# A change to a kernel

A Trainium2 kernel in raw Bass. Each change is traced through the code before it is run; then its result is given, and at the end why.

## The inputs

From the reference program:

~~~python
D_MODEL = 1024
BATCH = 1
SEQ = 512
DEPTH = 2
DEC_BATCH = 1
DEC_SEQ = 256
PAST_LEN = 128
GRID_W = 64
HEAD_DIM = 64
ROPE_THETA = 10000.0
NORM_EPS = 1e-6
Q_BLOCK = 128
A_Q_HEADS = 4
A_KV_HEADS = 2
CONV_CH = 256
CONV_WIDTH = 31
C_Q_HEADS = 4
C_KV_HEADS = 2
WINDOW = 128
GLA_HEADS = 4
GLA_DK = 64
GLA_DV = 64
GLA_RANK = 16
GLA_TAU = 16.0
GLA_CHUNK = 64
N_BRANCH = 4
BRANCH_W = 256
N_EXPERTS = 16
EXPERT_FF = 1024
EC_CAPACITY = 2
PLE_DIM = 256
A_COLS = (A_Q_HEADS + 2 * A_KV_HEADS) * HEAD_DIM
B_COLS = 2 * CONV_CH
C_COLS = (C_Q_HEADS + 2 * C_KV_HEADS) * HEAD_DIM
D_COLS = GLA_HEADS * (2 * GLA_DK + 2 * GLA_DV) + 2 * GLA_RANK
G_COLS = N_BRANCH * D_MODEL
IN_COLS = A_COLS + B_COLS + C_COLS + D_COLS + G_COLS
kernel_name = 'hybrid_parallel_encoder_ec_moe'
F32 = jnp.float32
~~~

The reference program's inputs, by name, type and shape:

~~~text
x_prompt: float32 [1, 512, 1024]
x_sample: float32 [1, 256, 1024]
p_prompt: float32 [2, 1, 512, 256]
p_sample: float32 [2, 1, 256, 256]
norm_mix: float32 [2, 1024]
w_in: float32 [2, 1024, 6688]
qk_norm: float32 [2, 2, 64]
sink_logit: float32 [2, 4]
conv_dw: float32 [2, 31, 256]
conv_dw_b: float32 [2, 256]
conv_ln_g: float32 [2, 256]
conv_ln_b: float32 [2, 256]
gla_w2: float32 [2, 2, 16, 256]
gla_b2: float32 [2, 2, 256]
gla_norm: float32 [2, 64]
w_branch: float32 [2, 4, 256, 1024]
w_out: float32 [2, 1024, 1024]
norm_ffn: float32 [2, 1024]
w_router: float32 [2, 1024, 16]
w_gate_e: float32 [2, 16, 1024, 1024]
w_up_e: float32 [2, 16, 1024, 1024]
w_down_e: float32 [2, 16, 1024, 1024]
norm_ple: float32 [2, 1024]
w_ple_gate: float32 [2, 1024, 1024]
w_ple_proj: float32 [2, 256, 1024]
norm_final: float32 [1024]
~~~

## The kernel

This version passes the check below. Parts that the changes do not touch are left out, as marked.

~~~python
from contextlib import ExitStack
import concourse.bass as bass
from concourse import mybir
import numpy as np
F32 = mybir.dt.float32
F32R = mybir.dt.float32r
I32 = mybir.dt.int32
U32 = mybir.dt.uint32
ALU = mybir.AluOpType
ACT = mybir.ActivationFunctionType
AX = mybir.AxisListType
DEPTH, D, SEQ, DEC = 2, 1024, 512, 256
TOK = SEQ + DEC
NT = TOK // 128
GROUPS = [(0, SEQ // 128), (SEQ // 128, NT)]
TILE_GROUP = [GROUPS[0]] * (SEQ // 128) + [GROUPS[1]] * (DEC // 128)
KT = D // 128
HD = 64
EPS = 1e-6
UC = 2592
IN_COLS = UC + 4 * D
NCH = 6
CW = UC // NCH
NB = 4
NE, CAPP, CAPS = 16, 2 * SEQ // 16, 2 * DEC // 16
CAP = CAPP + CAPS
# ... lines 27 to 32 left out
QA, KA, VA, UB, UG, QC, KC, VC, QD, KD, VD, RD, ZL = (
    0, 256, 384, 512, 768, 1024, 1280, 1408, 1536, 1792, 2048, 2304, 2560)
ES = 24
S_W, S_G, S_O, S_E = 0, 4 * NCH, 4 * NCH + 8, 4 * NCH + 16
S_P = S_E + ES * NE
SPL = S_P + 16
R_W, R_G, R_O, R_E, R_P = 0, 3, 4, 5, 5 + 16
# ... lines 40 to 48 stand in the diff
TPL = T_N2 + 12
C_O, C_P, CPL = 6, 8, 12
AA_P, AAPL = 36, 48
AD_P, ADPL = 12, 24
K_ID = 0
# ... lines 54 to 60 left out
def shape_constants():
# ... lines 62 to 92 left out
    sp = np.concatenate([-ts, ts], 1)
# ... lines 94 to 96 left out
def build(nc, x_p, x_s, p_p, p_s, norm_mix, w_in, qk_norm, sink, conv_w, conv_b, ln_g, ln_b, gla_w2, gla_b2,
# ... lines 98 to 100 left out
    with ctx:
# ... lines 102 to 106 left out
        g_d = nc.dram_tensor("gate_logits", [NF, 128, TOK], F32).ap()
        h2_d = nc.dram_tensor("h2_rows", [TOK, D], F32).ap()
        cst = sb("cst", [128, K_N])
        ident = cst[:, K_ID:K_ID + 128]
# ... lines 111 to 117 left out
        w2b = sb("w2b", [33, 512])
# ... lines 119 to 127 left out
        rqk = sb("rqk", [128, NT, 6])
        bns = sb("bns", [128, NT, 6])
        bnv = sb("bnv", [128, NT, 2])
        oss = sb("oss", [128, NT, 4])
        eps1, eps64 = sb("eps1", [128, 1]), sb("eps64", [128, 1])
# ... lines 133 to 143 left out
        raw = [at(f"raw{i}", [128, 1024], R0 + i * 4096) for i in range(RAW)]
# ... lines 145 to 158 left out
        ublk = u[:, :, 0:2048].rearrange("p t (b h n) -> p t b h n", h=2, n=256)
        urblk = ur[:, :, 0:2048].rearrange("p t (b h n) -> p t b h n", h=2, n=256)
        gates0 = at("gates0", [128, NB, NT, 128], M0 + 4 * 8192)
        gates = (gates0, u[:, :, 2048:2560].rearrange("p t (i n) -> p i t n", n=128))
# ... lines 163 to 192 left out
        def mix(name, shape, dt=F32):
            n = 4
            for v in shape[1:]:
                n *= v
            off = m_at[0]
            m_at[0] = (off + n + 31) // 32 * 32
            assert m_at[0] <= M0 + MIX, name
            return at(name, shape, off, dt)
# ... lines 201 to 208 left out
        s1 = mix("s1", [128, 384])
        s2 = mix("s2", [128, 384])
        s3 = mix("s3", [128, 384])
# ... lines 212 to 220 left out
        rA = mix("rA", [128, 2, 6, 2, HD])
# ... lines 222 to 236 left out
        def qk_bank(kind):
            b = 2 * (kind == "C")
            return (PS[:, b, :].rearrange("p (h n) -> p h n", n=128),
                    PS[:, b + 1, 0:256].rearrange("p (g n) -> p g n", n=128))
        m_at[0] = M0
# ... lines 242 to 252 stand in the diff
        s_hi = sem("s_hi")
        s_lo = sem("s_lo")
# ... lines 255 to 261 left out
        s_ssq, s_rqk = sem("s_ssq"), sem("s_rqk")
        s_bn, s_bnr = sem("s_bn"), sem("s_bnr")
        s_oss, s_or = sem("s_oss"), sem("s_or")
        s_xn = sem("s_xn")
        s_tp = sem("s_tp")
        s_thi = sem("s_thi")
        s_tlo = sem("s_tlo")
        s_acc = sem("s_acc")
        s_ea = sem("s_ea")
# ... lines 271 to 286 left out
        s_zs = sem("s_zs")
        s_zr = sem("s_zr")
# ... lines 289 to 295 left out
        s_g = [sem(f"s_g{i}") for i in range(11)]
        s_scan = sem("s_scan")
        s_h = [sem(f"s_h{i}") for i in range(10)]
        s_od = sem("s_od")
        s_fraw = [sem(f"s_fraw{i}") for i in range(FRAW)]
        s_fhi = sem("s_fhi")
        s_flo = sem("s_flo")
        s_fused = sem("s_fused")
        s_fev = sem("s_fev")
        s_fout = [sem(f"s_fout{i}") for i in range(2)]
        s_gl = [[sem(f"s_gl{n}_{i}") for i in range(NB)] for n in range(2)]
# ... lines 307 to 309 left out
        s_ga1, s_ga2 = sem("s_ga1"), sem("s_ga2")
        s_mg = sem("s_mg")
# ... lines 312 to 330 left out
        w_br_f = w_branch.rearrange("l b k n -> (l b k) n")
# ... lines 332 to 338 left out
        def cols(tile, nk, n):
            return tile[:, 0:nk * n].rearrange("p (k n) -> p k n", n=n)
# ... lines 341 to 346 stand in the diff
            return (s_ptA, l * 24 + m + 1) if m < 24 else (s_ptC, l * 24 + m - 24 + 1)
        def wait_alone(eng, sem_, value):
            value = eng.to_reg(value)
            eng.wait_ge(s_cst, 16)
            eng.wait_ge(sem_, value)
# ... lines 352 to 357 left out
        def _(sp):
            sp.dma_start(cst[:], consts).then_inc(s_cst, 16)
# ... lines 360 to 363 left out
            def load(step, j, src, r0, nk, c0, n):
                sp.wait_ge(s_lo, step + 1)
                fetch(j % RAW, src, r0, nk, c0, n)
            for t in range(2):
                sp.wait_ge(s_xin[t], 16)
            for l in range(DEPTH):
# ... lines 370 to 373 left out
                def load_gate(f):
                    if f < FRAW:
                        sp.wait_ge(s_lo, l * SPL + (S_G + RAW))
                    else:
                        sp.wait_ge(s_flo, l * NF + (f - FRAW + 1))
# ... lines 379 to 409 stand in the diff
                def expert(e, s):
                    if s < 16:
                        fetch(s, (wg_f, wu_f)[s // 4 % 2], l * (NE * D) + e * D + s % 4 * 256, 2, s // 8 * 512, 512)
# ... lines 413 to 415 left out
                for s in range(ES):
                    if s < RAW:
                        sp.wait_ge(s_lo, l * SPL + (S_E + s + 1))
                    elif s < RAW + 12:
                        sp.wait_ge(s_rt, l + 1)
                    expert(0, s)
                with sp.Fori(0, NE - 1) as e:
                    for s in range(ES):
                        sp.wait_ge(s_lo, l * SPL + e * ES + (S_E + s + 1 + RAW))
# ... lines 425 to 570 left out
        def _(act):
# ... lines 572 to 580 left out
            def hi(step, j, w, rounds):
                hi_part(step, j % RAW, w, l * LAND + ((rounds + j // RAW) * 16 + 16))
            def gate_hi(l, f):
                act.wait_ge(s_fraw[f % FRAW], l * (16 * len(range(f % FRAW, NF, FRAW))) + (f // FRAW * 16 + 16))
                act.wait_ge(s_fused, l * NF + f + 1)
                A(fhi[f % FSPLIT][:], raw[f % FRAW][:].rearrange("p (k n) -> p k n", n=128), ACT.Copy).then_inc(s_fhi, 1)
            def gate_out(l, f):
                act.wait_ge(s_fused, l * NF + (f + 1 + FSPLIT))
                if f >= 2:
                    act.wait_ge(s_fout[f % 2], l * (8 * NF) + f // 2 * 16)
                b = gate_bank(f)
                A(fout[f % 2], PS[:, b:b + 2, :].rearrange("p a n -> p (a n)")[:, 0:TOK], ACT.Copy).then_inc(s_fev, 1)
# ... lines 593 to 599 left out
            def t_hi(j, dst, src):
                act.wait_ge(s_tp, j + 1)
                A(dst, src, ACT.Copy).then_inc(s_thi, 1)
# ... lines 603 to 613 left out
            for l in range(DEPTH):
                norm(l, 0, T_N0, hT[0])
                def u_out(ck, t):
                    accumulated(act, l * CPL + ck, l * SPL + ck * 4 + 3, t)
                    A(u[:, t, bass.ds(ck * CW, CW)], PS[:, t, 0:CW], ACT.Copy).then_inc(s_ea, 1)
# ... lines 619 to 621 left out
                def w_chunk(ck, j, ahead):
                    for n in range(3 if ahead else 0):
                        hi_w(ck, j, 4 + n)
                    for t in range(NT):
                        u_out(ck, t)
                    if ahead:
# ... lines 628 to 647 stand in the diff
                            act.wait_ge(s_zr, l * NT + t + 1)
                        q, k = qk_bank(kind)
# ... lines 650 to 665 left out
                for n in range(49):
# ... lines 667 to 677 left out
                    if n >= 1 and unit(n - 1)[0] == "C":
# ... lines 679 to 683 left out
                        if h == 3:
                            act.wait_ge(s_sk, l * NT + t + 1)
                            A(es[:, 4 * t:4 * t + 4], sk[:, 4 * t:4 * t + 4], ACT.Exp).then_inc(s_es, 1)
                gate_hi(l, F_CONV + 1)
                act.wait_ge(s_bn, l + 1)
                A(bnv[:, :, 1], bnv[:, :, 1], ACT.Sqrt, bias=eps1[:]).then_inc(s_bnr, 1)
                for t in range(NT):
                    act.wait_ge(s_zn, l * NT + t + 1)
                    A(u[:, t, UB:UB + 256], zn[:, t % 2, :], ACT.Silu).then_inc(s_ob, 1)
                    if t == 1:
                        gate_out(l, F_CONV)
                        gate_hi(l, F_GLA)
# ... lines 696 to 701 stand in the diff
                    old = (TT if n % 2 == 0 else E3)
                    if n < NT:
                        act.wait_ge(s_g[0], l * NT + n + 1)
                        A(zlT[0:32, :], PS[0:32, 0, 0:128], ACT.Copy).then_inc(s_g[1], 1)
# ... lines 706 to 712 stand in the diff
                        A(buf[:, 0, :], PS[:, 1, :], ACT.Abs)
                        act.drain()
                        A(buf[:, 0, :], buf[:, 0, :], ACT.Exp, scale=-1.0)
                        act.drain()
# ... lines 717 to 722 stand in the diff
                for t in range(NT):
                    act.wait_ge(s_h[0], l * NT + t + 1)
                    A(E3[:, 0, :], PS[:, 0, :], ACT.Exp)
# ... lines 726 to 748 stand in the diff
                            act.wait_ge(s_gl[g % 2][i], l * 64 + (g // 2 * 16 + 16))
                            A(gates[g % 2][:, i], gates[g % 2][:, i], ACT.Sigmoid).then_inc(s_sg, 1)
                    if g >= 1:
                        hi(l * SPL + (S_G + g + 3), g + 3, 1024, R_G)
                        act.wait_ge(s_mg, l * 8 + g)
# ... lines 754 to 813 left out
        def _(dve):
# ... lines 815 to 818 left out
            def lo(step, j, w, slots=RAW):
                dve.wait_ge(s_hi, step + 1)
                V.tensor_tensor(wlo[j % SPLIT][:, 0:w], raw[j % slots][:, 0:w], whi[j % SPLIT][:, 0:w].bitcast(F32),
                                ALU.subtract).then_inc(s_lo, 1)
            def gate_lo(l, f):
                dve.wait_ge(s_fhi, l * NF + f + 1)
                V.tensor_tensor(flo[f % FSPLIT][:], raw[f % FRAW][:].rearrange("p (k n) -> p k n", n=128),
                                fhi[f % FSPLIT][:].bitcast(F32), ALU.subtract).then_inc(s_flo, 1)
            def t_lo(j, dst, src, hi_part):
                dve.wait_ge(s_thi, j + 1 + 2)
                V.tensor_tensor(dst, src, hi_part.bitcast(F32), ALU.subtract).then_inc(s_tlo, 1)
            def tbank(j, n=4, w=128):
                return PS[:, 6 + j % 2, 0:n * w].rearrange("p (k n) -> p k n", n=w)
            def normalise(l3, sq, st, t):
# ... lines 833 to 838 left out
                V.scalar_tensor_tensor(rows[:, t, :], rows[:, t, :], rs[:, t:t + 1], gain[:], ALU.mult,
                                       ALU.mult).then_inc(s_xn, 1)
# ... lines 841 to 850 left out
            def bc(ap, n):
                return ap.unsqueeze(2).broadcast_to([128, ap.shape[1], n])
            def heads(ap):
                return ap.rearrange("p (h d) -> p h d", d=HD)
# ... lines 855 to 877 stand in the diff
                    for pair in range(2):
                        qp = q_pair(kind, pair, t)[64:128]
                        V.tensor_tensor(qp, q[64:128, 2 * pair:2 * pair + 2, :], qp.bitcast(F32), ALU.subtract)
                    kl = k_lo(kind)[:, :, t * 128:(t + 1) * 128]
                    for g in range(2):
# ... lines 883 to 891 stand in the diff
                    sn_ = cst[:, K_RA + 256 + pt * HD:K_RA + 256 + (pt + 1) * HD]
                    x = u[:, t, QA:QA + 384]
                    V.tensor_tensor(heads(s2[:]), heads(x), bc(rqk[:, t, :], HD), ALU.mult)
# ... lines 895 to 898 left out
                    for hf in range(2):
                        o, i_ = 16 * hf, 16 * (1 - hf)
                        V.tensor_tensor(s3[:].rearrange("p (h a d) -> p h a d", a=2, d=32)[:, :, :, o:o + 16],
                                        s2[:].rearrange("p (h a d) -> p h a d", a=2, d=32)[:, :, :, i_:i_ + 16],
                                        sn_.rearrange("p (a d) -> p a d", d=32)[:, :, o:o + 16].unsqueeze(1)
                                        .broadcast_to([128, 6, 2, 16]), ALU.mult)
                    dve.drain()
                    if t >= 2:
# ... lines 907 to 913 stand in the diff
                qk_lo("A", NT - 1)
                qk_lo("C", NT - 1)
# ... lines 916 to 919 left out
                def tap(n):
                    k, c = n // 2, n % 2
                    z = zT[:, c, k:k + AW]
                    if k == 0:
                        V.tensor_scalar(zacc[:, c, :], z, cw[:, c, 0:1], cb[:, c:c + 1], ALU.mult,
                                        ALU.add).then_inc(s_conv, 1)
# ... lines 926 to 986 left out
                for t in range(NT):
# ... lines 988 to 992 left out
                    V.tensor_tensor(zn[:, t % 2, :], zn[:, t % 2, :], lng[:], ALU.mult)
                    dve.drain()
# ... lines 995 to 1000 stand in the diff
                    buf = (E3 if n % 2 == 0 else TT)
                    old = (TT if n % 2 == 0 else E3)
                    if n >= 1:
                        m = n - 1
                        dve.wait_ge(s_g[6], l * NT + m + 1)
                        V.tensor_tensor(old[:, 1, :].rearrange("p (a n) -> p a n", a=2),
                                        u[:, m, KD:KD + 256].unsqueeze(1).broadcast_to([128, 2, 256]),
                                        old[:, 1, :].rearrange("p (a n) -> p a n", a=2), ALU.mult).then_inc(s_g[7], 1)
                    if n < NT:
                        dve.wait_ge(s_g[3], l * NT + n + 1)
# ... lines 1011 to 1022 stand in the diff
                        if r >= c1_ - c0:
# ... lines 1024 to 1035 left out
                for n in range(NT + 1):
                    m = n - 1
                    if n >= 1:
                        wait_alone(dve, s_h[6], l * NT + m + 1)
# ... lines 1040 to 1045 stand in the diff
                            e = E3[:, k, :].rearrange("p (a n) -> p a n", a=2)
# ... lines 1047 to 1054 stand in the diff
                        for par in range(2):
                            V.tensor_copy(ob[:, :, par, :], PS[:, (5, 2)[par], 0:128].rearrange("p (a d) -> p a d", d=HD))
                        dve.drain().then_inc(s_h[9], 1)
                    if n < NT:
                        dve.wait_ge(s_h[3], l * NT + n + 1)
                        V.tensor_copy(TT[:, 2, :], PS[:, 4, :]).then_inc(s_h[5], 1)
                    if n >= 1:
# ... lines 1062 to 1087 stand in the diff
                        for i in range(NB):
                            dve.wait_ge(s_sg, l * 32 + 4 * g + i + 1)
                            if i < NB - 1:
                                dve.wait_ge(s_br[i], l * 8 + g + 1)
                            else:
                                dve.wait_ge(s_used, l * SPL + (S_G + g + 1 + SPLIT))
                            G = gates[g % 2][:, i]
                            V.tensor_tensor(G, G, PS[:, 2 * i:2 * i + 2, :].rearrange("p a n -> p (a n)")[:, 0:TOK]
                                            .rearrange("p (t n) -> p t n", n=128), ALU.mult).then_inc(s_gm[i], 1)
# ... lines 1097 to 1190 left out
        def _(pe):
# ... lines 1192 to 1194 left out
            def transposes(j, b, blocks, free, np_=128, w=128):
                sm_, v = free
                pe.wait_ge(sm_, v)
                for n, x in enumerate(blocks):
                    m = nc.tensor.transpose(PS[:, 6 + b, n * np_:(n + 1) * np_], x, ident[0:np_, 0:np_])
                m.then_inc(s_tp, 1)
# ... lines 1201 to 1238 left out
            def gate_step(l, f, k0=0, k1=KT):
                if k0 == 0:
                    pe.wait_ge(s_flo, l * NF + f + 1)
                    pe.wait_ge(s_fev, l * NF + f + 1)
                for k in range(k0, k1):
                    m = transposed(gate_bank(f), [w[f % FSPLIT][:, k, :] for w in (fhi, flo)],
                                   [lambda a, b, x=x: x[:, k, a * 128:b * 128] for x in hT], k == 0, k == KT - 1)
                if k1 == KT:
                    m.then_inc(s_fused, 1)
# ... lines 1248 to 1251 left out
            for l in range(DEPTH):
                norm(l, 0, T_N0)
                wait_alone(pe, s_tlo, l * TLL + lo_count(T_N0 + 11) + 2)
                with pe.Fori(0, NCH // 2) as i:
                    for j in range(2):
                        chunk(l * SPL + i * 8 + 4 * j, CW, lambda t: (s_ea, l * AAPL + i * 12 + (j * 6 + t + 1)))
                gate_step(l, F_ROPE)
# ... lines 1259 to 1265 stand in the diff
                        if t >= 1:
                            pe.wait_ge(low, l * NT + t)
# ... lines 1268 to 1274 left out
                for t in range(NT):
                    if t in (2, 4):
                        gate_step(l, F_Z + t // 2 - 1)
                    pe.wait_ge(s_zr, l * NT + t + 1)
# ... lines 1279 to 1285 left out
                for n in range(50):
# ... lines 1287 to 1298 left out
                    if 1 <= n <= 48:
# ... lines 1300 to 1304 left out
                        for k in range(nk):
                            mm = nc.tensor.transpose(PS[:, 2 + m % 2, k * 128:(k + 1) * 128],
                                                     P[:, m % 2, k * 128:(k + 1) * 128], ident)
                        mm.then_inc(s_pt, 1)
                    if n >= 2:
# ... lines 1310 to 1315 left out
                        for k in range(nk):
                            mm = nc.tensor.matmul(PS[:, 4 + (m // 4) % 2, h * HD:(h + 1) * HD],
                                                  PT[:, m % 2, k * 128:(k + 1) * 128], u[:, k0 + k, v0:v0 + HD],
                                                  start=k == 0, stop=k == nk - 1)
                        mm.then_inc(s_pv, 1)
                pe.wait_ge(s_conv, l * (2 * CONVW) + 2 * CONVW)
                pe.wait_ge(s_o, l * 12 + 12)
                for t in range(NT):
                    a0 = t * 128 + (PAD if t >= 4 else 0)
                    for c in range(2):
                        m = nc.tensor.transpose(PS[:, t, c * 128:(c + 1) * 128], zacc[:, c, a0:a0 + 128], ident)
# ... lines 1327 to 1332 stand in the diff
                    m = n - 1
                    if n < NT:
# ... lines 1335 to 1354 stand in the diff
                            pe.wait_ge(s_g[9], l * NT + n - 1)
                        old = (TT if n % 2 == 0 else E3)
                        for c in range(2):
                            cr = slice(64 * c, 64 * c + 64)
                            for d in range(2):
                                for h in range(4):
                                    mm = nc.tensor.matmul(
                                        PS[64 * (h % 2):64 * (h % 2) + 64, 4 + c, (2 * d + h // 2) * HD:(2 * d + h // 2 + 1) * HD],
# ... lines 1363 to 1368 stand in the diff
                    m = n - 1
                    if n < NT:
                        if n >= 1:
                            pe.wait_ge(s_h[1], l * NT + n)
                        if n >= 2:
                            pe.wait_ge(s_h[7], l * NT + n - 1)
                        for b, k in ((0, 1), (1, 0)):
                            for d in range(2):
                                mm = nc.tensor.matmul(PS[:, b, d * 256:(d + 1) * 256], cum[3 * d + k],
                                                      la[:, n, d * 256:(d + 1) * 256], start=True, stop=True)
                        mm.then_inc(s_h[0], 1)
                        gate_step(l, F_GLB + n, 0, KT // 2)
                    if n >= 1:
                        pe.wait_ge(s_h[4], l * NT + n)
                        pe.wait_ge(s_h[5], l * NT + n)
                        if n < NT:
                            pe.wait_ge(s_h[1], l * NT + n + 1)
                        for par in range(2):
                            g = slice(64 * par, 64 * par + 64)
                            for k in range(4):
                                mm = nc.tensor.matmul(PS[:, par, k * 128:(k + 1) * 128],
                                                      TT[g, 1, k * 128:(k + 1) * 128], TT[g, 0, k * 128:(k + 1) * 128],
                                                      start=True, stop=True)
# ... lines 1392 to 1397 stand in the diff
                            pe.wait_ge(s_h[9], l * NT + n - 1)
                        ga, gb = TILE_GROUP[m]
                        for par in range(2):
                            g = slice(64 * par, 64 * par + 64)
                            for p in range(2):
                                h = 2 * p + par
                                ob = PS[:, (5, 2)[par], p * HD:(p + 1) * HD]
                                for d in range(2):
                                    k = 2 * d + p
                                    mm = nc.tensor.matmul(ob, att[:, par, k * 128:(k + 1) * 128],
                                                          u[:, m, VD + h * HD:VD + (h + 1) * HD],
                                                          start=d == 0, stop=False, skip_group_check=True)
                                for d in range(2):
                                    k = 2 * d + p
                                    for c in range(2):
# ... lines 1413 to 1415 left out
                                        mm = nc.tensor.matmul(
# ... lines 1417 to 1420 left out
                        mm.then_inc(s_h[8], 1)
                    if n < NT:
                        pe.wait_ge(s_h[2], l * NT + n + 1)
                        if n >= 1:
                            pe.wait_ge(s_h[9], l * NT + n)
                        for b in range(3):
                            for k in range(4):
# ... lines 1428 to 1447 stand in the diff
                                           [lambda a, b, h=h: urblk[:, a:b, i, h, c] for h in (1, 0)], k == 0, k == 1)
                        m.then_inc(s_br[i] if i < NB - 1 else s_used, 1)
# ... lines 1450 to 1454 left out
                def router(t):
                    pe.wait_ge(s_thi, l * TPL + (T_N1 + 2 * t + 2 + 2))
                    for k in range(KT):
                        mm = nc.tensor.matmul(PS[:, 2, t * NE:(t + 1) * NE], hTf[:, k, t * 128:(t + 1) * 128],
# ... lines 1459 to 1461 left out
                for t in range(NT - 2, NT):
                    mm = router(t)
                mm.then_inc(s_rt, 1)
                pe.wait_ge(s_af, l + 1)
                for t in range(NT):
                    b, o = (3, t) if t < 4 else (4, t - 4)
                    mm = nc.tensor.transpose(PS[0:NE, b, o * 128:(o + 1) * 128], lg[:, t, :], ident)
                mm.then_inc(s_aft, 1)
                wait_alone(pe, s_pick, l + 1)
                for n in range(2):
                    mm = nc.tensor.transpose(PS[0:CAP, 5, n * NE:(n + 1) * NE], pick[:, n, :], ident[0:NE, 0:NE])
# ... lines 1473 to 1518 left out
    kind, t, h = ("A", "C")[n // 24], n % 24 // 4, n % 4
# ... lines 1520 to 1538 left out
        args.append(nc.dram_tensor(name, a.shape, mybir.dt.from_np(a.dtype), kind="ExternalInput").ap())
# ... lines 1540 to 1544 left out
~~~

## The check

Each version is built for the chip and then run in the instruction-level simulator with its race detector on. The run must end, and the outputs must be finite and agree with the reference within bounds. A version can fail by a data race, a semaphore race, a deadlock, NaN or inf, wrong values, a read of memory that it has not written, or a refusal by the build. The simulator fills memory that was never written with NaN and refuses most reads of bytes that still belong to an earlier tile. The race detector takes semaphore waits and drains, with what follows from them, as order. Queue order serves between TensorE's matmuls and transposes, except in the row-tile case below; on another engine it does not order a compute instruction's write after an earlier compute instruction's read, whatever the distance. It also counts as data races, when nothing orders them, two engines on one PSUM bank and 32-partition quadrant, reads included; two matmuls from different row tiles of one tiling mode into one bank and quadrant; and two Pool instructions in which different Q7 cores both read or both write the same 16 partitions, the cores being counted from each operand's start partition. A wait on an engine's compute instruction covers its earlier compute instructions. Most reads of SBUF or PSUM bytes last written under another tensor's name are refused, padding included.

## Change 1, to the kernel above

~~~diff
--- before.py
+++ after.py
@@ -40,9 +40,11 @@
 LAND = (R_P + 2) * 16
 RAW, SPLIT = 8, 4
 NF, FRAW, FSPLIT = NB * D // 128, 3, 2
-F_ROPE, F_Z, F_ATT, F_CONV, F_GLA, F_SCAN, F_GLB = 0, 6, 8, 17, 19, 25, 26
+F_ROPE, F_Z, F_ATT, F_CONV, F_GLA, F_SCAN, F_GLB, F_TAIL = 0, 5, 7, 16, 18, 24, 25, 31
 F_UNITS = [n for n in range(44) if n >= 16 or n % 2 == 0]
 T_N0, T_G, T_N1 = 0, 12, 24
+T_UNITS = [("AB", 0), ("AB", 1), ("C", 0), ("AB", 2), ("AB", 3), ("C", 1), ("AB", 4), ("AB", 5), ("C", 2),
+           ("D", 0), ("D", 1), ("D", 2)]
 T_E = T_N1 + 12
 T_P = T_E + 4 * NE + 2
 T_N2 = T_P + 6
@@ -242,11 +244,11 @@
         la = mix("la", [128, NT, 512])
         kvs = mix("kvs", [128, 2 * NT, 4, HD])
         E3 = mix("E3", [128, 3, 512])
+        osq = mix("osq", [128, 256])
         TT = mix("TT", [128, 3, 512])
         att = mix("att", [128, 2, 512])
         dec = mix("dec", [128, NT, 8])
         zlT = mix("zlT", [33, 128])
-        osq = mix("osq", [128, 256])
         PS = ctx.enter_context(nc.psum_tensor("PS", [128, 8, 512], F32))
         s_cst = sem("s_cst")
         s_raw = [sem(f"s_raw{i}") for i in range(ES)]
@@ -341,6 +343,22 @@
         def lo_count(j):
             return j + 1 if j < T_N1 else j + 1 - 12
         TLL = TPL - 12
+        def branch_units(n):
+            return [k for k, (kind, m) in enumerate(T_UNITS)
+                    if (kind == "AB" and m == n) or (kind == "C" and 2 * m + 1 == n)]
+        def branch_bank(k):
+            kind, m = T_UNITS[k]
+            return PS[:, (4, 3, 5)[m] if kind == "D" else 3, :].rearrange("p (k n) -> p k n", n=256)
+        def branch_src(k, h):
+            kind, m = T_UNITS[k]
+            if kind == "AB":
+                return [ublk[:, m, b, 0, h * 128:(h + 1) * 128] for b in (0, 1)]
+            return [ublk[:, t, 2 if kind == "C" else 3, 0, h * 128:(h + 1) * 128] for t in (2 * m, 2 * m + 1)]
+        def branch_dst(k, part):
+            kind, m = T_UNITS[k]
+            if kind == "AB":
+                return urblk[:, m, 0:2, part, :]
+            return urblk[:, 2 * m:2 * m + 2, 2 if kind == "C" else 3, part, :]
         def gate_bank(f):
             return 6
         def pt_done(l, m):
@@ -379,31 +397,42 @@
                     sp.dma_start(raw[f % FRAW][:].rearrange("p (k n) -> p k n", n=128),
                                  w_in_f[bass.ds(l * D, D), UC + f % NB * D + f // NB * 128:UC + f % NB * D + f // NB * 128 + 128]
                                  .rearrange("(k p) n -> p k n", p=128)).then_inc(s_fraw[f % FRAW], 16)
+                def load_branch(g):
+                    sp.wait_ge(s_lo, l * SPL + (S_G + g + 1))
+                    sp.dma_start(raw[g][:].rearrange("p (k n) -> p k n", n=128),
+                                 w_br_f[bass.ds(l * (NB * 256), NB * 256), g * 128:(g + 1) * 128]
+                                 .rearrange("(k p) n -> p k n", p=128)).then_inc(s_raw[g], 16)
+                def load_gates(g):
+                    for i in range(NB):
+                        if g >= 2:
+                            sp.wait_ge((s_mg, s_ga1, s_ga2, s_mg)[i], l * 8 + (g - 1))
+                        sp.dma_start(gates[g % 2][:, i], g_d[g * NB + i].rearrange("p (t n) -> p t n", n=128)
+                                     ).then_inc(s_gl[g % 2][i], 16)
                 for f in range(FRAW):
                     load_gate(f)
                 for f in range(NF):
                     if f + FRAW < NF:
                         load_gate(f + FRAW)
+                    if f == NF - 1:
+                        sp.wait_ge(s_flo, l * NF + NF)
+                        for g in range(FRAW):
+                            load_branch(g)
+                        sp.wait_ge(s_fout[0], l * (8 * NF) + 8 * NF)
+                        sp.wait_ge(s_fout[1], l * (8 * NF) + 8 * NF - 16)
+                        sp.wait_ge(s_h[8], l * NT + NT)
+                        load_gates(0)
                     sp.wait_ge(s_fev, l * NF + f + 2)
                     sp.dma_start(g_d[f], fout[f % 2]).then_inc(s_fout[f % 2], 16)
-                wait_alone(sp, s_flo, l * NF + NF)
-                wait_alone(sp, s_fused, l * NF + NF + FSPLIT)
+                sp.wait_ge(s_fused, l * NF + NF + FSPLIT)
+                sp.wait_ge(s_od, 2 * l + 2)
+                load_gates(1)
                 for n in range(2):
-                    wait_alone(sp, s_fout[n], l * (8 * NF) + 8 * NF)
-                for g in range(8):
-                    sp.wait_ge(s_lo, l * SPL + (S_G + g + 1))
-                    sp.dma_start(raw[g][:].rearrange("p (k n) -> p k n", n=128),
-                                 w_br_f[bass.ds(l * (NB * 256), NB * 256), g * 128:(g + 1) * 128]
-                                 .rearrange("(k p) n -> p k n", p=128)).then_inc(s_raw[g], 16)
-                for g in range(10):
+                    sp.wait_ge(s_fout[n], l * (8 * NF) + 8 * NF)
+                for g in range(FRAW, 8):
+                    load_branch(g)
+                for g in range(2, 10):
                     if g < 8:
-                        for i in range(NB):
-                            if g < 2:
-                                sp.wait_ge(s_od, l + 1)
-                            else:
-                                sp.wait_ge((s_mg, s_ga1, s_ga2, s_mg)[i], l * 8 + (g - 1))
-                            sp.dma_start(gates[g % 2][:, i], g_d[g * NB + i].rearrange("p (t n) -> p t n", n=128)
-                                         ).then_inc(s_gl[g % 2][i], 16)
+                        load_gates(g)
                     if g >= 2:
                         j = g - 2
                         load(l * SPL + (S_O + j), j, w_out_f, l * D + (j % 4) * 256, 2, (j // 4) * 512, 512)
@@ -628,20 +657,22 @@
                         hi_w(ck, j, 7)
                 for n in range(4):
                     hi(l * SPL + n, n, 2 * CW, R_W)
-                with act.Fori(0, 2) as i:
-                    for j in range(2):
-                        w_chunk(i * 2 + j, 4 * j, True)
-                w_chunk(4, 0, True)
+                for ck in range(5):
+                    w_chunk(ck, 4 * (ck % 2), True)
+                    if ck == 1:
+                        act.wait_ge(s_ssq, l + 1)
+                        A(rqk[:], rqk[:], ACT.Sqrt, bias=eps64[:]).then_inc(s_rqk, 1)
+                    if ck == 2:
+                        act.drain()
+                        for t in range(NT):
+                            A(u[:, t, UG:UG + 256], u[:, t, UG:UG + 256], ACT.Sigmoid).then_inc(s_zs, 1)
                 act.wait_ge(s_lo, l * SPL + (S_G + RAW))
                 gate_hi(l, 0)
                 w_chunk(5, 4, False)
                 for t in range(NT):
-                    A(u[:, t, UG:UG + 256], u[:, t, UG:UG + 256], ACT.Sigmoid).then_inc(s_zs, 1)
-                act.wait_ge(s_ssq, l + 1)
-                A(rqk[:], rqk[:], ACT.Sqrt, bias=eps64[:]).then_inc(s_rqk, 1)
-                for t in range(NT):
-                    gate_hi(l, t + 1)
-                    gate_out(l, t)
+                    if t < NT - 1:
+                        gate_hi(l, t + 1)
+                        gate_out(l, t)
                     for kind, landed, done in (("A", s_tA, s_qA), ("C", s_tC, s_qC)):
                         act.wait_ge(landed, l * NT + t + 1)
                         if kind == "C":
@@ -696,6 +727,8 @@
                 gate_out(l, F_CONV + 1)
                 A(u[:, :, RD:RD + 256], u[:, :, RD:RD + 256], ACT.Silu)
                 act.drain().then_inc(s_g[10], 1)
+                def branch_hi(k):
+                    t_hi(l * TPL + (T_G + k), branch_dst(k, 1), branch_bank(k))
                 act.wait_ge(s_az, l + 1)
                 for n in range(NT + 1):
                     buf = (E3 if n % 2 == 0 else TT)
@@ -706,7 +739,7 @@
                     if n >= 1:
                         act.wait_ge(s_g[5], l * NT + n)
                         A(old[:, 1, :], PS[:, 2, :], ACT.Exp)
-                        A(dec[:, n - 1, :], PS[:, 3, 0:8], ACT.Exp)
+                        A(dec[:, n - 1, :], PS[:, 0, 128:136], ACT.Exp)
                         act.drain().then_inc(s_g[6], 1)
                     if n < NT:
                         act.wait_ge(s_g[2], l * NT + n + 1)
@@ -717,6 +750,8 @@
                         A(buf[:, 0, :], buf[:, 0, :], ACT.Ln, bias=1.0).then_inc(s_g[3], 1)
                         gate_hi(l, F_GLA + n + 1)
                         gate_out(l, F_GLA + n)
+                        for k in branch_units(n):
+                            branch_hi(k)
                 gate_hi(l, F_GLB)
                 gate_out(l, F_SCAN)
                 act.wait_ge(s_scan, l + 1)
@@ -726,23 +761,25 @@
                     A(E3[:, 1, :], PS[:, 0, :], ACT.Exp, scale=-1.0)
                     A(E3[:, 2, :], PS[:, 1, :], ACT.Exp)
                     act.drain().then_inc(s_h[1], 1)
-                    if t < NT - 1:
-                        gate_hi(l, F_GLB + t + 1)
+                    gate_hi(l, F_GLB + t + 1)
                     gate_out(l, F_GLB + t)
                     act.wait_ge(s_h[3], l * NT + t + 1)
                     A(TT[:, 0, :], PS[:, 2, :], ACT.Copy)
                     A(TT[:, 1, :], PS[:, 3, :], ACT.Copy)
                     act.drain().then_inc(s_h[4], 1)
-                act.wait_ge(s_oss, l + 1)
-                A(oss[:], oss[:], ACT.Sqrt, bias=eps64[:]).then_inc(s_or, 1)
-                for c in range(2):
-                    if c == 1:
-                        act.wait_ge(s_od, l + 1)
-                        for n in range(4):
-                            hi(l * SPL + (S_G + n), n, 1024, R_G)
-                    for t in range(NT):
-                        t_hi(l * TPL + (T_G + 6 * c + t), urblk[:, t, 2 * c:2 * c + 2, 1, :],
-                             PS[:, 6 + t % 2, :].rearrange("p (k n) -> p k n", n=256))
+                act.wait_ge(s_oss, 2 * l + 1)
+                A(oss[:, 0:4], oss[:, 0:4], ACT.Sqrt, bias=eps64[:]).then_inc(s_or, 1)
+                branch_hi(9)
+                branch_hi(10)
+                act.wait_ge(s_oss, 2 * l + 2)
+                A(oss[:, 4:6], oss[:, 4:6], ACT.Sqrt, bias=eps64[:]).then_inc(s_or, 1)
+                act.wait_ge(s_h[8], l * NT + NT)
+                hi(l * SPL + S_G, 0, 1024, R_G)
+                branch_hi(11)
+                hi(l * SPL + (S_G + 1), 1, 1024, R_G)
+                hi(l * SPL + (S_G + 2), 2, 1024, R_G)
+                gate_out(l, F_TAIL)
+                hi(l * SPL + (S_G + 3), 3, 1024, R_G)
                 for g in range(9):
                     if g < 8:
                         for i in range(NB):
@@ -855,23 +892,29 @@
             dve.wait_ge(s_cst, 16)
             for l in range(DEPTH):
                 norm(l, 0, T_N0)
-                with dve.Fori(0, NCH // 2) as i:
-                    for j in range(8):
-                        lo(l * SPL + i * 8 + j, j, 2 * CW)
+                for ck in range(NCH):
+                    for n in range(4):
+                        lo(l * SPL + ck * 4 + n, (ck % 2) * 4 + n, 2 * CW)
+                    if ck == 1:
+                        dve.wait_ge(s_ea, l * AAPL + 6 + 6)
+                        for t in range(NT):
+                            x = u[:, t, QA:QA + 384]
+                            sq = rA[:, t % 2, 0:3].rearrange("p h a d -> p (h a d)")
+                            V.tensor_tensor(sq, x, x, ALU.mult)
+                            dve.drain()
+                            V.tensor_reduce(rqk[:, t, :], heads(sq), AX.X, ALU.add)
+                        dve.drain().then_inc(s_ssq, 1)
+                    if ck == 3:
+                        dve.wait_ge(s_rqk, l + 1)
+                        V.reciprocal(rqk[:], rqk[:])
+                        for t in range(NT):
+                            dve.wait_ge(s_zs, l * NT + t + 1)
+                            V.tensor_tensor(u[:, t, UB:UB + 256], u[:, t, UB:UB + 256], u[:, t, UG:UG + 256],
+                                            ALU.mult).then_inc(s_zr, 1)
                 gate_lo(l, 0)
                 dve.wait_ge(s_smallx, l + 1)
                 dve.wait_ge(s_ea, l * AAPL + 36 + 6)
                 dve.wait_ge(s_used, l * SPL + (S_G + SPLIT))
-                for t in range(NT):
-                    x = u[:, t, QA:QA + 384]
-                    V.tensor_tensor(s3[:] if t % 2 else s1[:], x, x, ALU.mult)
-                    dve.drain()
-                    V.tensor_reduce(rqk[:, t, :], heads(s3[:] if t % 2 else s1[:]), AX.X, ALU.add)
-                dve.drain().then_inc(s_ssq, 1)
-                for t in range(NT):
-                    dve.wait_ge(s_zs, l * NT + t + 1)
-                    V.tensor_tensor(u[:, t, UB:UB + 256], u[:, t, UB:UB + 256], u[:, t, UG:UG + 256],
-                                    ALU.mult).then_inc(s_zr, 1)
                 def qk_lo(kind, t):
                     dve.wait_ge(s_qA if kind == "A" else s_qC, l * NT + t + 1)
                     q, k = qk_bank(kind)
@@ -883,9 +926,6 @@
                         m = V.tensor_tensor(kl[:, g:g + 1, :], k[:, g:g + 1, :], k_hi(kind, g, t, t + 1).bitcast(F32),
                                             ALU.subtract)
                     m.then_inc(s_lA if kind == "A" else s_lC, 1)
-                dve.wait_ge(s_rqk, l + 1)
-                V.reciprocal(rqk[:], rqk[:])
-                dve.drain()
                 for t in range(NT):
                     pt = t - TILE_GROUP[t][0]
                     cs_ = cst[:, K_RA + pt * HD:K_RA + (pt + 1) * HD]
@@ -907,7 +947,8 @@
                         dve.wait_ge(s_tA, l * NT + t - 1)
                     V.tensor_tensor(rA[:, t % 2], twice(s1), twice(s3), ALU.add)
                     dve.drain().then_inc(s_rA, 1)
-                    gate_lo(l, t + 1)
+                    if t < NT - 1:
+                        gate_lo(l, t + 1)
                     if t >= 1:
                         qk_lo("A", t - 1)
                         qk_lo("C", t - 1)
@@ -995,6 +1036,14 @@
                     V.tensor_tensor(zn[:, t % 2, :], zn[:, t % 2, :], lnb[:], ALU.add).then_inc(s_zn, 1)
                     if t == 3:
                         gate_lo(l, F_GLA)
+                def branch_lo(k):
+                    t_lo(l * TPL + (T_G + k), branch_dst(k, 0), branch_bank(k), branch_dst(k, 1))
+                od4 = u[:, :, QD:QD + 256].rearrange("p t (h d) -> p t h d", d=HD)
+                def od_norm(a, b):
+                    V.reciprocal(oss[:, a:b, :], oss[:, a:b, :])
+                    dve.drain()
+                    V.tensor_tensor(od4[:, a:b], od4[:, a:b], oss[:, a:b, :].unsqueeze(3).broadcast_to([128, b - a, 4, HD]),
+                                    ALU.mult).then_inc(s_od, 1)
                 dve.wait_ge(s_g[10], l + 1)
                 dve.wait_ge(s_az, l + 1)
                 for n in range(NT + 1):
@@ -1011,12 +1060,16 @@
                         V.scalar_tensor_tensor(la[:, n, :], PS[:, 1, :], 0.0, buf[:, 0, :], ALU.min,
                                                ALU.subtract).then_inc(s_g[4], 1)
                         gate_lo(l, F_GLA + n + 1)
+                        branch_lo(branch_units(n)[0])
                     if n >= 1:
                         dve.wait_ge(s_g[8], l * NT + m + 1)
                         for c in range(2):
                             V.tensor_copy(kvs[:, 2 * m + c, :, :],
                                           PS[:, 4 + c, 0:256].rearrange("p (a n) -> p a n", n=HD))
                         dve.drain().then_inc(s_g[9], 1)
+                    if n < NT:
+                        for k in branch_units(n)[1:]:
+                            branch_lo(k)
                 for r in range(1, 8):
                     for (a, b) in GROUPS:
                         c0, c1_ = 2 * a, 2 * b
@@ -1040,6 +1093,9 @@
                         for par in range(2):
                             V.copy_predicated(att[:, par, :], cst[:, K_GM:K_GM + 512].bitcast(I32), PS[:, par, :])
                         dve.drain().then_inc(s_h[7], 1)
+                    if n == NT:
+                        dve.wait_ge(s_or, 2 * l + 1)
+                        od_norm(0, 4)
                     if n < NT:
                         dve.wait_ge(s_h[1], l * NT + n + 1)
                         for k, (src, f) in enumerate(((QD, 0.125), (KD, 1.0), (QD, 0.125))):
@@ -1047,8 +1103,7 @@
                             V.scalar_tensor_tensor(e, u[:, n, src:src + 256].unsqueeze(1).broadcast_to([128, 2, 256]),
                                                    f, e, ALU.mult, ALU.mult)
                         dve.drain().then_inc(s_h[2], 1)
-                        if n < NT - 1:
-                            gate_lo(l, F_GLB + n + 1)
+                        gate_lo(l, F_GLB + n + 1)
                     if n >= 1:
                         dve.wait_ge(s_h[8], l * NT + m + 1)
                         ob = u[:, m, QD:QD + 256].rearrange("p (a h d) -> p a h d", h=2, d=HD)
@@ -1062,26 +1117,19 @@
                         V.tensor_tensor(osq[:], u[:, m, QD:QD + 256], u[:, m, QD:QD + 256], ALU.mult)
                         dve.drain()
                         V.tensor_reduce(oss[:, m, :], heads(osq[:]), AX.X, ALU.add)
-                        if n == NT:
+                        if m in (3, NT - 1):
                             dve.drain().then_inc(s_oss, 1)
                         ot = u[:, m, QD:QD + 256]
                         V.tensor_tensor(heads(ot), heads(ot), gng[:].unsqueeze(1).broadcast_to([128, 4, HD]), ALU.mult)
                         dve.drain()
                         V.tensor_tensor(ot, ot, u[:, m, RD:RD + 256], ALU.mult)
-                def t_lo_branches(c, t):
-                    t_lo(l * TPL + (T_G + 6 * c + t), urblk[:, t, 2 * c:2 * c + 2, 0, :],
-                         PS[:, 6 + t % 2, :].rearrange("p (k n) -> p k n", n=256), urblk[:, t, 2 * c:2 * c + 2, 1, :])
-                od4 = u[:, :, QD:QD + 256].rearrange("p t (h d) -> p t h d", d=HD)
-                dve.wait_ge(s_or, l + 1)
-                V.reciprocal(oss[:], oss[:])
-                dve.drain()
-                V.tensor_tensor(od4, od4, oss[:].unsqueeze(3).broadcast_to([128, NT, 4, HD]),
-                                ALU.mult).then_inc(s_od, 1)
-                for t in range(NT):
-                    t_lo_branches(0, t)
-                for t in range(NT):
-                    t_lo_branches(1, t)
-                for n in range(4):
+                branch_lo(9)
+                branch_lo(10)
+                dve.wait_ge(s_or, 2 * l + 2)
+                od_norm(4, 6)
+                lo(l * SPL + S_G, 0, 1024)
+                branch_lo(11)
+                for n in range(1, 4):
                     lo(l * SPL + (S_G + n), n, 1024)
                 for g in range(9):
                     if g < 8:
@@ -1259,7 +1307,7 @@
                 pe.wait_ge(s_ea, l * AAPL + 36 + 6)
                 pe.wait_ge(s_fev, l * NF + 2)
                 for t in range(NT):
-                    if t > 0:
+                    if 0 < t < NT - 1:
                         gate_step(l, F_ROPE + t)
                     for kind, r, made, low, done in (("A", rA, s_rA, s_lA, s_tA), ("C", rC, s_rC, s_lC, s_tC)):
                         pe.wait_ge(made, l * NT + t + 1)
@@ -1327,6 +1375,14 @@
                     m.then_inc(s_zb, 1)
                 for f in range(2):
                     gate_step(l, F_CONV + f)
+                def branch_transposes(k):
+                    if k < 9:
+                        pe.wait_ge(s_tlo, l * TLL + (T_G + k + 2))
+                    out = branch_bank(k)
+                    for h in range(2):
+                        for n, x in enumerate(branch_src(k, h)):
+                            mm = nc.tensor.transpose(out[:, n, h * 128:(h + 1) * 128], x, ident)
+                    mm.then_inc(s_tp, 1)
                 pe.wait_ge(s_az, l + 1)
                 cum = [cst[:, K_CUM + n * 128:K_CUM + (n + 1) * 128] for n in range(6)]
                 for n in range(NT + 1):
@@ -1335,20 +1391,25 @@
                         pe.wait_ge(s_ob, l * NT + NT)
                         if n >= 1:
                             pe.wait_ge(s_g[1], l * NT + n)
+                        if n >= 2:
+                            pe.wait_ge(s_g[6], l * NT + n - 1)
                         nc.tensor.transpose(PS[0:32, 0, 0:128], u[:, n, ZL:ZL + 32], ident).then_inc(s_g[0], 1)
                     if n >= 1:
                         pe.wait_ge(s_g[4], l * NT + n)
                         for d in range(2):
                             nc.tensor.matmul(PS[:, 2, d * 256:(d + 1) * 256], cum[3 * d + 2],
                                              la[:, m, d * 256:(d + 1) * 256], start=True, stop=True)
+                    if n < NT:
+                        pe.wait_ge(s_g[1], l * NT + n + 1)
+                        nc.tensor.matmul(PS[:, 1, :], zlT[0:33, :], w2b[0:33, :], start=True, stop=True).then_inc(s_g[2], 1)
+                    if n >= 1:
                         for k in range(4):
-                            mm = nc.tensor.matmul(PS[:, 3, 2 * k:2 * k + 2], la[:, m, k * 128:(k + 1) * 128],
+                            mm = nc.tensor.matmul(PS[:, 0, 128 + 2 * k:130 + 2 * k], la[:, m, k * 128:(k + 1) * 128],
                                                   cst[:, K_IND:K_IND + 2], start=True, stop=True)
                         mm.then_inc(s_g[5], 1)
                     if n < NT:
-                        pe.wait_ge(s_g[1], l * NT + n + 1)
-                        nc.tensor.matmul(PS[:, 1, :], zlT[0:33, :], w2b[0:33, :], start=True, stop=True).then_inc(s_g[2], 1)
                         gate_step(l, F_GLA + n)
+                        branch_transposes(branch_units(n)[0])
                     if n >= 1:
                         wait_alone(pe, s_g[7], l * NT + n)
                         if n >= 2:
@@ -1363,6 +1424,9 @@
                                         old[cr, 1, d * 256 + h * HD:d * 256 + (h + 1) * HD],
                                         u[cr, m, VD + h * HD:VD + (h + 1) * HD], start=True, stop=True)
                         mm.then_inc(s_g[8], 1)
+                    if n < NT:
+                        for k in branch_units(n)[1:]:
+                            branch_transposes(k)
                 gate_step(l, F_SCAN)
                 pe.wait_ge(s_scan, l + 1)
                 for n in range(NT + 1):
@@ -1392,6 +1456,8 @@
                         mm.then_inc(s_h[6], 1)
                     if n < NT:
                         gate_step(l, F_GLB + n, KT // 2, KT)
+                    else:
+                        gate_step(l, F_TAIL, 0, 2)
                     if n >= 1:
                         pe.wait_ge(s_h[7], l * NT + n)
                         if n >= 2:
@@ -1428,20 +1494,22 @@
                                 mm = nc.tensor.transpose(PS[:, 2 + b, k * 128:(k + 1) * 128],
                                                          E3[:, b, k * 128:(k + 1) * 128], ident)
                         mm.then_inc(s_h[3], 1)
-                wait_alone(pe, s_fev, l * NF + NF + 1)
-                for c in range(2):
-                    if c == 1:
-                        wait_alone(pe, s_od, l + 1)
-                    for t in range(NT):
-                        transposes(None, t % 2, [ublk[:, t, 2 * c + k // 2, 0, (k % 2) * 128:(k % 2) * 128 + 128]
-                                                 for k in range(4)], (s_tlo, l * TLL + (T_G + 6 * c + t + 1)))
-                pe.wait_ge(s_tlo, l * TLL + (T_G + 12 + 2))
+                pe.wait_ge(s_od, 2 * l + 1)
+                branch_transposes(9)
+                branch_transposes(10)
+                gate_step(l, F_TAIL, 2, KT)
+                pe.wait_ge(s_od, 2 * l + 2)
+                branch_transposes(11)
                 for g in range(8):
                     pe.wait_ge(s_lo, l * SPL + (S_G + g + 1 + RAW))
                     w = [x[g % SPLIT][:].rearrange("p (k n) -> p k n", n=128) for x in (whi, wlo)]
                     for i in range(NB):
                         if g >= 1:
                             pe.wait_ge(s_gm[i], l * 8 + g)
+                        elif i < 3:
+                            pe.wait_ge(s_tlo, l * TLL + (T_G + (9, 11, 12)[i] + 2))
+                        else:
+                            pe.wait_ge(s_fev, l * NF + NF + 1)
                         for k in range(2):
                             c = slice(k * 128, (k + 1) * 128)
                             m = transposed(2 * i, [x[:, 2 * i + k, :] for x in w],
~~~

### Trace

1. The diff, hunk by hunk.
 - Constants: F_ROPE..F_TAIL renumbered; T_UNITS lists 12 branch units.
 - `osq` moves ahead of `TT`, `att`, `dec`, `zlT`.
 - Helpers: branch unit, bank (3; 4, 3, 5 for D), source and destination.
 - SP: branch weights 0..2 and gates 0 load before the last gate store; gates 1 after `s_od` 2l+2.
 - ACT: chunk loop unrolled, `rqk` Sqrt after chunk 1, Sigmoid after chunk 2; `dec` read from bank 0 columns 128:136; branch_hi inside the GLA loop; `oss` in two parts; tail reordered.
 - DVE: chunk loop unrolled, squares in `rA`, gating at ck 3; branch_lo in the GLA loop; od_norm in two parts.
 - PE: `dec` matmul to bank 0 behind the zlT matmul; branch transposes; F_TAIL split 0..2 and 2..8; new waits before the branch matmuls.

2. Gate numbering. PE runs 0, then 1..4 in rope, 5 and 6 at F_Z, 7..15, 16 and 17, 18..23, 24, 25..30, then 31. That is 32 = NF. ACT's rope runs gate_hi 1..5 and gate_out 0..4; DVE runs gate_lo 1..5. In the scan loop, gate_hi and gate_lo reach 25+5+1 = 31. The F_Z and F_ATT lines of ACT and DVE are left out; spans between names, 2 and 9, are unchanged. The numbering closes.

3. Chunk phase. DVE lo uses slot (ck%2)*4+n, the old 0..7 cycle. At ck 1 it waits `s_ea` l*48+12. PE's chunk c waits count c*6+t+1 and the end is 42, so there is an offset of 6 and 12 means chunk 0 is out. Columns 0:384 lie in chunk 0 (0:432). Squares alternate rA[0], rA[1]; the drain in trip t+1 separates reduce t from write t+2. ACT reaches `s_ssq` after chunk 1, which needs only lo of chunk 1, issued first. No cycle.

4. Sigmoid covers 768:1024, in chunks 1 and 2. It follows w_chunk(2) and `act.drain()`. DVE multiplies UB after `s_zs`. The drain after `V.reciprocal(rqk[:], rqk[:])` is gone: is the later `bc(rqk[:, t, :], HD)` ordered? DVE's later lo of chunk 5 raises `s_lo` to S_G+8; ACT waits for that before gate_hi(0); DVE's gate_lo(0) waits `s_fhi`. The round trip covers the reciprocal.

5. Scratch `rA` is live while whi and wlo are. Its offset and theirs stand in left-out lines, so no overlap can be shown from the print.

6. Mix bytes from M0: la 0..12288, kvs ..24576, E3 ..30720, osq ..31744, TT ..37888, att ..41984, dec ..42176, zlT ..42688. gates0 is 32768..45056, clear of osq. It covers TT, att, dec and zlT. SP waits `s_h[8]` NT before load_gates(0); PE's last att and TT reads precede that increment, and DVE's dec use precedes `s_scan`. Ordered. The initialisation of att and zlT behind `s_az` is left out.

7. load_gates(0) reads g_d[0..3]. `s_fout[0]` 256 means 16 stores, f=0..30; `s_fout[1]` 240 means 15, f=1..29. Store 31 is not yet issued, so these counts are exact. load_branch(0..2) overwrites the gate raw slots after `s_flo` 32, when gate_lo(31) has read raw[1].

8. GLA loop, bank 0. PE trip n: transpose z(n) waits `s_g[1]` n and `s_g[6]` n-1. dec of trip n-1 was read before its `s_g[6]`, which makes n-1. The dec matmul follows `s_g[1]` n+1, so ACT's zlT read of bank 0 is over; at n=6 the wait of trip 5 (count 6) already covered it. n=1 has no earlier dec. Bank 1 is rewritten after `s_g[4]` n, DVE's read. No bank conflict.

9. Bank 3. branch_transposes(k) waits `s_tlo` 12+k+2 with offset 2, so units 0..k-1 are read out. Trip 1: AB1 is k=1, C0 is k=2. PE issues k=1, the kv matmuls, then k=2; DVE does lo 1, waits `s_g[8]`, copies, lo 2; ACT does hi 1 then hi 2. Every wait has its producer earlier on another queue. Trip 5 gives k=7 and 8. DVE finishes lo 8 before its scan, and `s_scan` precedes PE's scan-loop writes.

10. Destinations. Unit AB writes KA/VA and UG with hi and QA/UB with lo. PE has waited `s_o` 12 and `s_ob` NT, so attention reads and the Silu are over. Layout [2, 256] with h*128 matches the consumer's `urblk[:, a:b, i, h, c]`.

11. First half of D. `s_oss` 2l+1 comes at m=3 after a drain; ACT's Sqrt follows its loop, which needs PE's n=5 only. DVE at n=6 waits `s_or` 2l+1, then od_norm(0,4) on tiles 0..3, untouched by m=5. PE then transposes to banks 4 and 3. Bank 3 was read by ACT under `s_h[4]` 6 and bank 4 by DVE under `s_h[5]` 6, both waited on by PE at n=6. Closed.

12. Second half. The last `ot` multiply has no drain after it, but od_norm(4,6) drains between the reciprocal and its multiply. The Sqrt of 4:6 follows `s_oss` 2l+2. Bank 5 is written after `s_od` 2l+2, behind DVE's read of ob.

13. Early hi on ACT. la, kvs and E3 lie in M0..32768, which the gates0 offset suggests whi and wlo share. ACT waits `s_oss` 2l+2 (osq read) and `s_h[8]` NT (PE done with la, kvs), so the write is ordered wherever the slots lie. DVE's lo follows the same waits.

14. Tail for deadlock. SP at f=31 needs `s_flo` 32 and `s_h[8]` 6, which need gate_lo(31) and PE's first part of F_TAIL but not the second half or gate_out(31). hi 0..2 need raw[0..2], already issued. branch_hi(11) needs `s_od` 2l+2, which needs hi 9, 10 and `s_or` 2l+2, both earlier on ACT. gate_out(31) needs PE's second half of F_TAIL, behind units 9 and 10. hi 3 needs raw[3], loaded after store 31, which follows gate_out(31); it stands after it. No cycle.

15. F_TAIL accumulates in banks 6 and 7, with the units between in 4 and 3. The Trainium skill states that a first matmul clears the has_written bits of its own bank only, so the partial sum survives.

16. Branch matmuls. i=0 waits tlo count 9 (A needs unit 7), i=1 waits 11 (bank 3 unit 10 read), i=2 waits 12 (banks 4 and 5), i=3 `s_fev` NF+1 (banks 6, 7). gates 1 loads over VD/RD after `s_od` 2l+2, when those are read.

17. Weighing: no printed line gives a fault. The riskiest new access is load_gates(0) over att and TT, closed by `sp.wait_ge(s_h[8], l * NT + NT)` with osq moved below it. What remains is the unprinted place of `rA` and of the att initialisation. The forecast is a pass.

Verdict before the run: it passes the check (chance of passing: 73 in 100).

### Result

The version passed the check. It also gave the right result on a Trainium2 chip.

## Why change 1 passed

A near version failed with a data race:

~~~text
RaceCondition: Single-core race (core 0)
WRITE(gates0_92) without proper synchronization with prior op WRITE(osq_141) which is DVE instruction #576, but this WRITE is only synchronized with DVE instructions through #571. The current op is SDMA packets on HWDGE queue of SP (qSPDynamicHW) engines 0,1,2,3,4,5,6,7,8,9,10,11,12,13,14,15 (#93 on engine 0).
Prior Instruction I-5662 : DVE TensorTensor out=[dt.float32@osq_141_set:[[256, 128], [1, 256]]] in=[dt.float32@u_76_set+14496:[[15552, 128], [1, 256]], dt.float32@u_76_set+14496:[[15552, 128], [1, 256]]] op=AluOpType.mult 
[cut]
~~~

From that version to this one:

~~~diff
--- before.py
+++ after.py
@@ -245,9 +245,9 @@
         kvs = mix("kvs", [128, 2 * NT, 4, HD])
         E3 = mix("E3", [128, 3, 512])
+        osq = mix("osq", [128, 256])
         TT = mix("TT", [128, 3, 512])
         att = mix("att", [128, 2, 512])
         dec = mix("dec", [128, NT, 8])
         zlT = mix("zlT", [33, 128])
-        osq = mix("osq", [128, 256])
         PS = ctx.enter_context(nc.psum_tensor("PS", [128, 8, 512], F32))
         s_cst = sem("s_cst")
~~~

The place most likely to break is SP's early `load_gates(0)`, a DMA into `gates0` behind `sp.wait_ge(s_h[8], l * NT + NT)`. That wait covers PE's last matmuls and the DVE work PE had waited for. It does not cover DVE's work after its own wait on `s_h[8]`: `V.tensor_tensor(osq[:], ...)` for the last tile comes later.

By the code, `gates0` spans M0+32768 to M0+45056. With `osq` declared before `TT`, it takes 30720..31744, below that range. In the near version `osq` came last, at 41664..42688, inside it.

The message names exactly this pair: WRITE(`gates0_92`), from the SP queue, against WRITE(`osq_141`), DVE #576, with DVE ordered only through #571. Its input offset 14496 is 5*2592+1536, so it is tile 5's square. Moving one declaration removes the overlap.

`TT`, `att`, `dec` and `zlT` still reach into `gates0`, but their last uses precede the `s_h[8]` count. The early `hi` on ACT waits for `s_oss` 2l+2, after the last reduce of `osq`, so it is ordered after every use of `osq` wherever its buffers lie.

The deciding rule is from the code and the message: a wait orders only what its increment follows. The version also gave the right result on the chip.

The trace in hindsight. Step 6 decided it: it summed the bytes, put `osq` at 30720..31744 against `gates0` from 32768, and tied TT and att to `s_h[8]`. Step 13 closed the other use of that region through `s_oss` 2l+2. The recounted gate numbers, semaphore counts and bank waits agree with the code.



Step 5, on where `rA` lies, rested on left-out lines, as did the att and zlT initialisation in step 6. Step 13's sharing of M0..32768 by whi and wlo was a guess from an offset, though its closing holds without it. The pass settles these doubts for the simulator; the chip run adds a right result.

To carry over. When a DMA into a buffer that overlays scratch is moved earlier, add up the bytes of each scratch tensor in the overlap and check that the awaited increment follows that tensor's last use on every engine, not only on the engine that signals.
